# A change to a kernel

A Trainium2 kernel in raw Bass. Each change is traced through the code before it is run; then its result is given, and at the end why.

## The inputs

From the reference program:

~~~python
D_MODEL = 1024
BATCH = 1
SEQ = 2048
DEPTH = 2
DEC_BATCH = 8
DEC_SEQ = 1
PAST_LEN = 512
PAGE_SIZE = 128
N_A = DEPTH // 2
N_B = DEPTH - N_A
H_A = 4
DK_A = D_MODEL // 2 // H_A
DV_A = D_MODEL // H_A
DK_TOT = H_A * DK_A
DV_TOT = H_A * DV_A
GATE_RANK = 16
GATE_TAU = 16.0
GLA_CHUNK = 64
GLA_IN = 2 * DK_TOT + 2 * DV_TOT + GATE_RANK
HD_B = 64
H_B = D_MODEL // HD_B
D_B = H_B * HD_B
KV_OUT = 2 * D_B + H_B
Q_BLOCK = 128
EPS = 1e-6
kernel_name = "yoco_gla_fox_decoder_step"
_drawn_inputs = setup_inputs
def setup_inputs(seed: int = 0) -> dict:
    key = jax.random.key(seed)
    ks = jax.random.split(key, 32)
    f32 = jnp.float32
    n_pages = PAST_LEN // PAGE_SIZE
    used = DEC_BATCH * n_pages
    n_pool = used + (used + 3) // 4
    nrm = lambda k, shape, s: jax.random.normal(k, shape, f32) * s
    page_table = jax.random.permutation(ks[0], n_pool)[:used].reshape(DEC_BATCH, n_pages).astype(jnp.int32)
    return {
        "x_prompt": nrm(ks[1], (BATCH, SEQ, D_MODEL), 1.0),
        "x_sample": nrm(ks[2], (DEC_BATCH, DEC_SEQ, D_MODEL), 1.0),
        "c_prompt": nrm(ks[3], (BATCH, D_MODEL), 1.0),
        "c_sample": nrm(ks[4], (DEC_BATCH, D_MODEL), 1.0),
        "state_gla": nrm(ks[5], (N_A, DEC_BATCH, H_A, DK_A, DV_A), 1.0),
        "cache_k": nrm(ks[6], (n_pool, PAGE_SIZE, H_B, HD_B), 1.0),
        "cache_v": nrm(ks[7], (n_pool, PAGE_SIZE, H_B, HD_B), 1.0),
        "cache_logf": jax.nn.log_sigmoid(3.5 + nrm(ks[8], (n_pool, PAGE_SIZE, H_B), 1.5)),
        "page_table": page_table,
        "ada_w": nrm(ks[9], (DEPTH, D_MODEL, 3 * D_MODEL), 0.5 * D_MODEL ** -0.5),
        "ada_b": nrm(ks[10], (DEPTH, 3 * D_MODEL), 0.02),
        "gla_w_in": nrm(ks[11], (N_A, D_MODEL, GLA_IN), D_MODEL ** -0.5),
        "gla_w_g2": nrm(ks[12], (N_A, GATE_RANK, DK_TOT), GATE_RANK ** -0.5),
        "gla_b_g": nrm(ks[13], (N_A, DK_TOT), 0.1),
        "gla_onorm": 1.0 + nrm(ks[14], (N_A, DV_A), 0.02),
        "gla_w_out": nrm(ks[15], (N_A, DV_TOT, D_MODEL), DV_TOT ** -0.5),
        "kv_ada_w": nrm(ks[16], (D_MODEL, 2 * D_MODEL), 0.5 * D_MODEL ** -0.5),
        "kv_ada_b": nrm(ks[17], (2 * D_MODEL,), 0.02),
        "w_kv": nrm(ks[18], (D_MODEL, KV_OUT), D_MODEL ** -0.5),
        "b_f": jax.random.uniform(ks[19], (H_B,), f32, 1.0, 6.0),
        "k_norm": 1.0 + nrm(ks[20], (HD_B,), 0.02),
        "fox_w_in": nrm(ks[21], (N_B, D_MODEL, 2 * D_B), D_MODEL ** -0.5),
        "q_norm": 1.0 + nrm(ks[22], (N_B, HD_B), 0.02),
        "fox_w_out": nrm(ks[23], (N_B, D_B, D_MODEL), D_B ** -0.5),
    }
def setup_inputs(seed=0):
    import zlib
    import numpy as np
    out = dict(_drawn_inputs(seed))
    spreads = {}
    factors = {'cache_logf': 3.871, 'gla_onorm': 8.0, 'k_norm': 2.93, 'q_norm': 8.0}
    for name, (base, spread) in spreads.items():
        noise = np.random.default_rng([zlib.crc32(name.encode()), seed]).standard_normal(out[name].shape)
        drawn = base * np.exp(spread * noise) if base else spread * noise
        out[name] = __import__('jax').numpy.asarray(drawn.astype(out[name].dtype))
    for name, factor in factors.items():
        out[name] = (out[name] * factor).astype(out[name].dtype)
    return out
~~~

## The kernel

This version passes the check below. Parts that the changes do not touch are left out, as marked.

~~~python
from contextlib import ExitStack
import concourse.bass as bass
from concourse import mybir
P = 128
NB = 512
F32 = mybir.dt.float32
F32R = mybir.dt.float32r
BF16 = mybir.dt.bfloat16
I32 = mybir.dt.int32
ALU = mybir.AluOpType
ACT = mybir.ActivationFunctionType
AX = mybir.AxisListType
ds = bass.ds
# ... lines 14 to 22 left out
    g.ident = g.keep("ident", [P, P], F32)
    g.ident16 = g.keep("ident16", [P, P], BF16)
    g.eps = g.keep("eps", [P, 1], F32)
    g.one = g.keep("one", [P, 1], F32)
# ... lines 27 to 45 left out
def modulation_phase(nc, g):
    D, K, NC = g.D, g.K, g.NS + 1
# ... lines 48 to 55 left out
    with ExitStack() as st:
        sb = lambda n, s, d=F32: st.enter_context(nc.sbuf_tensor(n, s, d))
# ... lines 58 to 75 left out
        with nc.Block() as block:
            @block.sync
            def _(sp):
# ... lines 79 to 88 left out
                at = 0
# ... lines 90 to 207 left out
def projection_phase(nc, g, name, x_rows, x_sample, shift_block, scale_block, plan, loads=(), gate=None):
    D, K, T, NT, NS, NC = g.D, g.K, g.T, g.NT, g.NS, g.NS + 1
    HD = g.HD
    UB = NT + 1
    ROUNDS = NT // LINES
    NG = T // NB
# ... lines 214 to 220 left out
    with ExitStack() as st:
        sb = lambda n, s, d=F32: st.enter_context(nc.sbuf_tensor(f"{name}_{n}", s, d))
        sem = lambda n: g.sem(f"{name}_{n}")
# ... lines 224 to 357 left out
        with nc.Block() as block:
# ... lines 359 to 557 left out
            def _(dve):
# ... lines 559 to 588 left out
                def evacuate(p, j, t):
# ... lines 590 to 614 left out
                    if p.kind == "headnorm":
# ... lines 616 to 624 left out
                        dve.tensor_tensor(split(out), split(ps), r.unsqueeze(2).broadcast_to([rows, heads, HD]),
                                          ALU.mult).then_inc(dve_chain, 1)
                        dve.wait_ge(dve_chain, c + 3)
                        dve.tensor_tensor(split(out), split(out),
                                          p.norm[0:rows, :].unsqueeze(1).broadcast_to([rows, heads, HD]),
                                          ALU.mult).then_inc(evac_done, 1)
                    if p.kind == "logf":
# ... lines 632 to 634 left out
                        dve.scalar_tensor_tensor(a, x, -1.0, x, ALU.mult, ALU.max).then_inc(dve_chain, 1)
                        dve.wait_ge(helped, hn + 1)
                        dve.scalar_tensor_tensor(out, x, 0.0, a, ALU.min, ALU.subtract).then_inc(dve_chain, 1)
# ... lines 638 to 652 left out
                for p in plan:
                    if p.kind == "headnorm" and p.scale is not None:
                        dve.tensor_scalar(p.norm, p.norm, p.scale, None, ALU.mult).then_inc(loads_fixed, 1)
# ... lines 656 to 678 left out
            def _(pool):
                def low(h, u):
                    t = XS * h + u
                    pool.wait_ge(hi_done, t + 1)
                    pool.tensor_tensor(h_lo[:, :, ds(t * P, P)], f_tile[u % 2].rearrange("p (k c) -> p k c", c=P),
                                       h_hi[:, :, ds(t * P, P)].bitcast(F32), ALU.subtract).then_inc(lo_done, 1)
# ... lines 685 to 695 left out
                pool.tensor_tensor(hs_lo[:, :, 0:NS], f_tile[0][:, 0:K * NS].rearrange("p (k c) -> p k c", c=NS),
                                   hs_hi[:, :, 0:NS].bitcast(F32), ALU.subtract).then_inc(lo_done, 1)
# ... lines 698 to 714 left out
def split_output_weight(act, dve, w_raw, w_hi, w_lo, w_loaded, hi_done, ready, K, row_scale=None, scaled=None):
# ... lines 716 to 722 left out
    if dve is not None:
        if row_scale is not None:
            dve.wait_ge(w_loaded, 16)
            for k in range(K):
                dve.tensor_scalar(w_raw[:, k, :], w_raw[:, k, :], row_scale[k], None, ALU.mult).then_inc(scaled, 1)
# ... lines 728 to 731 left out
def gla_phase(nc, g):
    D, K, NT, NS, HA, DV = g.D, g.K, g.NT, g.NS, g.HA, g.DV
    Q4, HALF = P // 4, P // 2
    NC = NS + 1
    with ExitStack() as st:
        sb = lambda n, s, d=F32: st.enter_context(nc.sbuf_tensor(f"gl_{n}", s, d))
        sem = lambda n: g.sem(f"gl_{n}")
# ... lines 739 to 752 left out
        S = sb("S", [P, HA, DV])
# ... lines 754 to 789 left out
        with nc.Block() as block:
            @block.sync
            def _(sp):
# ... lines 793 to 799 left out
                def load_sg(c):
                    sp.dma_start(sg[:, :], g.sg_gla[ds(c * P, P), :]).then_inc(sg_loaded, 16)
                def load_v(c):
                    sp.dma_start(v[:, :], g.v_gla[ds(c * P, P), :]).then_inc(v_loaded, 16)
                def store_x1(c):
                    sp.dma_start(g.x1[ds(c * P, P), :], y[:, :]).then_inc(x1_stored, 16)
                def step(c, first, last):
# ... lines 807 to 815 left out
                    sp.dma_start(x[:, :], g.i.x_prompt[0, ds(c * P, P), :]).then_inc(x_loaded, 16)
# ... lines 817 to 824 left out
                sp.dma_start(gate[:, :], g.mods[0:1, G0:G0 + D].broadcast_to([P, D])).then_inc(gate_loaded, 16)
# ... lines 826 to 833 left out
                def load_s(s):
# ... lines 835 to 838 left out
                    sp.dma_start(v_all[u], g.v_gla_s[s:s + 1, :].broadcast_to([P, HA * DV])).then_inc(v_all_loaded[u], 16)
# ... lines 840 to 853 left out
            def _(pe):
                def attend(c):
                    pe.wait_ge(att_in_ready, c + 1)
                    for hh in range(HA):
                        a = ps_att[:, hh * P:(hh + 1) * P]
                        pe.matmul(a, k_far[:, hh, :], q_far[:, hh, :], start=True, stop=False, skip_group_check=True)
                        for i in range(2):
                            lo = slice(2 * i * Q4, (2 * i + 1) * Q4)
                            hi = slice((2 * i + 1) * Q4, (2 * i + 2) * Q4)
# ... lines 863 to 933 left out
            def _(act):
# ... lines 935 to 952 left out
                def norm_scale(c, rows=P):
# ... lines 954 to 958 left out
                    act.activation(ln_ms[0:rows, :], stats[0:rows, :], ACT.Ln, scale=1.0 / DV,
                                   bias=g.eps[0:rows, :]).then_inc(stat_chain, 1)
# ... lines 961 to 987 left out
            def _(dve):
# ... lines 989 to 1015 left out
                def mask(c):
                    dve.wait_ge(att_full, c + 1)
                    dve.tensor_tensor(att[:, :, :], ps_att[:, :].rearrange("p (h c) -> p h c", c=P),
                                      g.keep_le[:, :].unsqueeze(1).broadcast_to([P, HA, P]), ALU.mult).then_inc(att_ready, 1)
# ... lines 1020 to 1033 left out
                def low(c):
                    for a in range(2):
                        dve.wait_ge(oT_hi_done, 2 * c + a + 1)
                        dve.tensor_tensor(oT_lo[:, 4 * a:4 * a + 4, :], ps_oT[a], oT_hi[:, 4 * a:4 * a + 4, :].bitcast(F32),
                                          ALU.subtract).then_inc(oT_lo_done, 1)
# ... lines 1039 to 1080 left out
                for s in range(NS):
# ... lines 1082 to 1087 left out
                    for hh in range(HA):
                        cols, at = slice(hh * DV, (hh + 1) * DV), hh * NS + s
# ... lines 1090 to 1092 left out
                    for hh in range(HA):
                        cols, at = slice(hh * DV, (hh + 1) * DV), hh * NS + s
# ... lines 1095 to 1100 left out
                dve.tensor_tensor(oT_lo[:, :, 0:NS], g.bank[4][:, 0:K * NS].rearrange("p (k c) -> p k c", c=NS),
                                  oT_hi[:, :, 0:NS].bitcast(F32), ALU.subtract).then_inc(oT_lo_done, 2)
# ... lines 1103 to 1115 left out
def fox_projections(nc, g):
    with ExitStack() as st:
# ... lines 1118 to 1121 left out
        projection_phase(nc, g, "fox", g.x1, g.x1_s, g.mod_fox, g.mod_fox + g.K, plan,
                         [(norm, g.i.q_norm[0:1, :].broadcast_to([P, g.HD]))])
def attention_phase(nc, g):
    T, NT, HD, HB, NG = g.T, g.NT, g.HD, g.HB, g.T // NB
    R = NB // P
    exp_units = [(G, i) for G in range(NG) for i in range(R * G + R)]
    UN = len(exp_units)
    units_to = lambda G: R * (G + 1) * (G + 2) // 2
    PAIRS = HB // 2
    PG = g.PAGES
# ... lines 1132 to 1140 stand in the diff
                  21: (NEXT, "turn", 2, 0), 23: (NEXT, "m_row", 0, 0), 25: (NEXT, "turn", 2, 1),
                  26: (OWN, "sum", 2, 0), 28: (OWN, "spread", 2, 0), 30: (NEXT, "m_row", 1, 0),
                  32: (NEXT, "turn", 3, 0), 35: (NEXT, "turn", 3, 1), UN: (NEXT, "m_row", 2, 0)}
    def slots_with(*whose):
        slots, n_turn = [[] for _ in range(UN + 1)], 0
        for e, (who, (kind, a, b)) in max_slots:
            if who in whose:
                slots[e].append((who, kind, a, b, e + AHEAD - (UN if who == NEXT else 0)))
                if e + 1 == len(max_slots) or (a, b) in ((R * G + R - 1, G) for G in range(NG)):
# ... lines 1150 to 1156 left out
    for f in [("turn", 0, 0), ("turn", 0, 1), ("turn", 1, 0)] + ahead[0:2] + [("turn", 1, 1)] + ahead[2:4] + \
            [("m_max", 0, 0), ("turn", 2, 0)] + ahead[4:6] + [("m_row", 0, 0)] + ahead[6:8] + [("turn", 2, 1)] + ahead[8:12] + \
            [("m_max", 1, 0), ("turn", 3, 0)] + ahead[12:15] + [("m_row", 1, 0)] + ahead[15:18] + [("turn", 3, 1)] + \
            ahead[18:24] + [("m_max", 2, 0), ("m_row", 2, 0)]:
        first_slots.append((OWN,) + f + ((n_max if f[0] == "max" else FIRST),))
        n_max += f[0] == "max"
        FIRST += f[0] in ("turn", "m_row")
    start_slots, AT_START = slots_with(OWN, NEXT)
    mid_slots, EACH = slots_with(LAST, OWN, NEXT)
    end_slots, _ = slots_with(LAST, OWN)
# ... lines 1167 to 1172 stand in the diff
        sem = lambda n: g.sem(f"at_{n}")
        rows = [sb(f"{n}_rows", [P, NT, P]) for n in "qk"]
# ... lines 1175 to 1181 stand in the diff
        p_sum = [sb(f"p_sum{s}", [P, 2, NB]) for s in range(2)]
# ... lines 1183 to 1189 stand in the diff
        table = sb("table", [1, g.NS * PG], I32)
        half = [slice(0, HD), slice(HD, P)]
        lf, F, in_tile = v[0][0:HB, :, :], v[1][0:HB, :, :], hi[1][1][0:HB, :].bitcast(F32).rearrange("p (t c) -> p t c", c=P)
        f_parts = hi[0][1][0:HB, :], lo[0][1][0:HB, :]
        totals, tile_ones = sb("totals", [HB, NT]), sb("tile_ones", [HB, NT])
        logf_turned, logf_kept, sums_made, sums_stored = sem("logf_turned"), sem("logf_kept"), sem("sums_made"), sem("sums_stored")
        sum_masks = sem("sum_masks")
# ... lines 1197 to 1202 stand in the diff
        st_full, p_ready, p_used, p_added = sem("st_full"), sem("p_ready"), sem("p_used"), sem("p_added")
        o_copied, spread_ready = sem("o_copied"), sem("spread_ready")
        o_stored = [sem(f"o_stored{s}") for s in range(2)]
        table_loaded, lf_loaded = sem("table_loaded"), sem("lf_loaded")
# ... lines 1207 to 1210 left out
        pair_of = lambda b: bank(b, 2).rearrange("p (a c) -> p a c", a=2)
        bank_st, bank_max, bank_o, bank_turn = (0, 2), 4, bank(6), bank(7)
# ... lines 1213 to 1238 left out
            with eng.Fori(0, PAIRS // 2 - 1) as j:
                step(j, 1)
                step(j + 1, 0)
            step(PAIRS // 2 - 1, 1)
# ... lines 1243 to 1251 stand in the diff
        with nc.Block() as block:
            @block.sync
            def _(sp):
                def load_rows(j, u):
                    for tile, src in zip(rows, (g.q_fox, g.k_rows)):
                        sp.dma_start(tile[:, :, :], src.rearrange("(t p) n -> p t n", p=P)[:, :, ds((2 * j + u) * P, P)])\
                            .then_inc(rows_loaded, 16)
                def load_v(j, u):
                    sp.dma_start(v[u][:, :, :], g.v_rows.rearrange("(t p) n -> p t n", p=P)
                                 [:, :, ds((2 * j + u) * P, P)]).then_inc(v_loaded[u], 16)
                def load_f(j, u):
# ... lines 1263 to 1268 stand in the diff
                def filler(j, u, base, kind, G, b, n):
                    if kind != "m_row":
                        return
                    sp.wait_ge(turn_used, base + n + 1 + 1)
                    for a in range(2):
                        for row, src in ((0, m_hi), (1, m_lo)):
                            at = a * HD + row
                            sp.dma_start(more[0][u][at:at + 1, G * NB:(G + 1) * NB].bitcast(F32)
                                         .rearrange("a (r c) -> a r c", c=P), src[a * R:(a + 1) * R, :].bitcast(F32))\
# ... lines 1278 to 1284 stand in the diff
                    sp.dma_start(g.lf_pages[:, w, ds((2 * j + u) * HB, HB)],
                                 g.i.cache_logf[ds(number, 1)].rearrange("a s h -> (a s) h")).then_inc(lf_loaded, 16)
                    sp.wait_ge(page_done, PG * (2 * j + u) + w + 1)
                    sp.dma_start(page[w % 2][:, :], g.i.cache_k[ds(number, 1)].rearrange("a s h d -> (a s) (h d)"))\
                        .then_inc(page_loaded[w % 2], 16)
                def step(j, u):
                    is_more = not is_last(j, u)
                    if is_more:
                        nxt = following(j, u)
                        sp.wait_ge(turn_full, before(j, u))
                        load_rows(*nxt)
                        sp.wait_ge(max_full, UN * (2 * j + u) + AHEAD + 1)
                        if is_first(j, u):
                            sp.wait_ge(cleared, len(clears))
                        load_f(*nxt)
                        load_v(*nxt)
# ... lines 1301 to 1306 stand in the diff
                            elif kind != "sum":
                                filler(*whose(who, j, u), before(j, u), kind, a, b, n)
                        if e in (page_at[1], page_at[3]):
                            load_page(j, u, 2 + (e == page_at[3]))
                        if is_more and e in (page_at[5], page_at[7]):
                            load_page(*nxt, (e == page_at[7]) * 1)
                sp.dma_start(table[:, :], g.i.page_table.rearrange("(a b) n -> a (b n)", a=1)).then_inc(table_loaded, 16)
                load_rows(0, 0)
                load_q_sample(0, 0)
                sp.wait_ge(sums_made, 5)
                load_v(0, 0)
# ... lines 1318 to 1324 stand in the diff
                    filler(0, 0, 0, kind, a, b, n)
                sp.wait_ge(table_loaded, 16)
                load_page(0, 0, 0)
                load_page(0, 0, 1)
                run_steps(sp, step)
                for who, kind, a, b, n in tail_slots:
                    if kind == "spread":
                        store_o(PAIRS // 2 - 1, 1, AFTER, a, n)
                sp.wait_ge(lf_loaded, 16 * g.NS * PG)
                for s in range(2):
                    sp.wait_ge(o_stored[s], 16 * (PAIRS * NG // 2 + 1))
            @block.tensor
            def _(pe):
# ... lines 1338 to 1341 left out
                def two_heads(bank_at, cols, left, right, l_cols, r_cols, first, last):
                    for a in range(2):
                        mm = pe.matmul(bank(bank_at + a)[:, cols], left[half[a], l_cols], right[half[a], r_cols],
                                       start=first, stop=last, skip_group_check=True)
                    return mm
                def turn(j, u, base, a, b, n, at=bank_turn, spare=0):
                    if (a, b) == (0, 0):
                        pe.wait_ge(rows_loaded, 32 * (2 * j + u) + 32)
                    pe.wait_ge(turn_used, base + n + 1 - spare)
                    for r in range(R):
                        mm = pe.transpose(at[:, r * P:(r + 1) * P], rows[b][:, R * a + r, :], g.ident[:, :])
# ... lines 1353 to 1368 stand in the diff
                    pe.matmul(at[0:2 * R, 0:P], m[:, :], g.ident[:, :], start=True, stop=True).then_inc(turn_full, 1)
                def sums(j, u, base, G, n):
                    pe.wait_ge(p_added, UN * (2 * j + u) + units_to(G) + PT)
                    pe.wait_ge(turn_used, base + n + 1)
                    for r in range(R):
                        for a in range(2):
                            mm = pe.matmul(bank_turn[:, 2 * r + a:2 * r + a + 1], p_sum[G % 2][:, a, r * P:(r + 1) * P], ones[:, :],
                                           start=True, stop=True)
                    mm.then_inc(turn_full, 1)
# ... lines 1378 to 1388 stand in the diff
                def logits(j, u, e):
                    G, i = exp_units[e]
                    skip = max(0, i - R * G) * P
                    keys, queries, cols = slice(i * P, (i + 1) * P), slice(G * NB + skip, (G + 1) * NB), slice(skip, NB)
                    b = bank_st[e % 2]
                    two_heads(b, cols, hi[1][u], hi[0][u], keys, queries, i < R * G, False)
                    two_heads(b, cols, hi[1][u], lo[0][u], keys, queries, False, False)
                    two_heads(b, cols, lo[1][u], hi[0][u], keys, queries, False, False)
                    two_heads(b, cols, more[1][u], more[0][u], keys, queries, False, True).then_inc(st_full, 1)
                def weigh_v(j, u, e):
# ... lines 1399 to 1404 left out
                    pe.wait_ge(p_ready, UN * h + e + 1 + 2)
# ... lines 1406 to 1419 left out
                def unit(j, u, e):
# ... lines 1421 to 1427 left out
                    for at, t, c, n in maxes:
                        if c == t // R:
                            max_wait(*at, t, c, n)
# ... lines 1431 to 1433 left out
                    for at, t, c, n in maxes:
                        if c != t // R:
                            max_wait(*at, t, c, n)
# ... lines 1437 to 1462 left out
                pe.wait_ge(max_done, AHEAD + 1)
                pe.wait_ge(turn_used, FIRST + 1)
# ... lines 1465 to 1468 left out
            def _(act):
                def filler(j, u, base, kind, a, b, n, at=bank_turn):
# ... lines 1471 to 1473 left out
                    act.activation(hi[b][u][:, a * NB:(a + 1) * NB], at, ACT.Copy).then_inc(turn_hi, 1)
                def exponential(j, u, e):
# ... lines 1476 to 1478 left out
                    act.wait_ge(st_full, UN * h + e + 1)
                    act.wait_ge(p_used, UN * h + e + 1)
                    act.wait_ge(p_added, UN * h + e + 1)
                    act.activation(p_tile[e % PT][:, :, skip:NB], pair_of(bank_st[e % 2])[:, :, skip:NB], ACT.Exp)\
                       .then_inc(p_ready, 1)
                def copy_o(j, u, G):
                    h = 2 * j + u
                    act.wait_ge(p_used, UN * h + units_to(G) + PT)
                    if G >= 2 or not is_first(j, u):
                        act.wait_ge(turn_used, use_done("spread", j, u, G - 2) + 1)
                    act.activation(o_raw[G % 2][:, :], bank_o, ACT.Copy).then_inc(o_copied, 1)
                def step(j, u):
                    for e in range(UN + 1):
                        if e < UN:
                            exponential(j, u, e)
                        for who, kind, a, b, n in slots_of(j, u)[e]:
                            filler(*whose(who, j, u), before(j, u), kind, a, b, n)
                        for G in range(NG):
                            if units_to(G) == e:
# ... lines 1498 to 1504 stand in the diff
            @block.vector
            def _(dve):
                def filler(j, u, base, kind, a, b, n, at=lambda n: bank_max, turn_at=lambda n: bank_turn):
                    h = 2 * j + u
                    if kind == "turn":
                        dve.wait_ge(turn_hi, 2 * NG * h + 2 * a + b + 1)
                        cols = slice(a * NB, (a + 1) * NB)
                        dve.tensor_tensor(lo[b][u][:, cols], turn_at(n), hi[b][u][:, cols].bitcast(F32), ALU.subtract)\
                           .then_inc(turn_used, 1)
                    if kind == "max":
                        t, c = a, b
                        w = min(NB, (t + 1) * P - c * NB)
# ... lines 1517 to 1524 stand in the diff
                        dve.tensor_reduce(m[:, :].rearrange("p (a r) -> p a r", a=2), chunk_max[:, :, :, 0:G + 1], AX.X, ALU.max)\
                           .then_inc(m_ready, 1)
                    if kind == "m_row":
                        G = a
# ... lines 1529 to 1531 left out
                        dve.tensor_scalar(m_hi[:, :], src, -1.0, None, ALU.mult).then_inc(m_chain, 1)
                        dve.wait_ge(m_chain, NG * h + G + 1)
                        dve.scalar_tensor_tensor(m_lo[:, :], src, -1.0, m_hi[:, :].bitcast(F32), ALU.mult, ALU.subtract)\
                           .then_inc(turn_used, 1)
                def score_page(j, u, n):
# ... lines 1537 to 1539 left out
                    if n % 2 == 0:
                        dve.wait_ge(page_loaded[w % 2], 32 * h + 16 * (w // 2) + 16)
                        dve.tensor_tensor(page[w % 2][:, :], page[w % 2][:, :], q_sample[u][:, :], ALU.mult).then_inc(page_prod, 1)
                    else:
                        dve.wait_ge(page_prod, PG * h + w + 1)
                        dve.tensor_reduce(g.scores[:, w, ds(h * HB, HB)], page[w % 2][:, :].rearrange("p (h d) -> p h d", d=HD),
                                          AX.X, ALU.add).then_inc(page_done, 1)
                def invert(j, u, base, G, n):
                    h, s = 2 * j + u, G % 2
# ... lines 1549 to 1562 stand in the diff
                    elif kind == "spread":
                        finish(j, u, base, a, n)
                    else:
                        filler(j, u, base, kind, a, b, n)
                def step(j, u):
                    for e in range(UN + 1):
# ... lines 1569 to 1572 left out
                def forget_sums():
# ... lines 1574 to 1580 left out
                    dve.tensor_tensor_scan(flat(F), flat(in_tile), flat(lf), 0.0, ALU.mult, ALU.add).then_inc(sums_made, 1)
# ... lines 1582 to 1588 left out
                    dve.tensor_scalar(f_parts[0], flat(F), -1.0, None, ALU.mult).then_inc(sums_made, 1)
# ... lines 1590 to 1592 left out
                dve.sem_inc(turn_used, 1)
                dve.sem_inc(max_done, 1)
# ... lines 1595 to 1597 left out
                for s in range(2):
                    dve.sem_inc(o_stored[s], 16)
# ... lines 1600 to 1606 left out
            def _(pool):
# ... lines 1608 to 1615 left out
                def add(j, u, e):
# ... lines 1617 to 1623 left out
                    pool.wait_ge(p_ready, UN * h + e + 1 + 2)
                    if i == 0:
                        pool.tensor_tensor(p_sum[s][:, :, :], p_tile[e % PT][:, :, :],
                                           zero[:, :].unsqueeze(2).broadcast_to([P, 2, NB]), ALU.add).then_inc(p_added, 1)
# ... lines 1628 to 1630 left out
                    else:
                        pool.wait_ge(p_added, UN * h + e + PT)
# ... lines 1633 to 1638 left out
                pool.wait_ge(cleared, len(clears))
                run_steps(pool, step)
def sample_attention(nc, g):
    NS, HB, HD, D, PG = g.NS, g.HB, g.HD, g.D, g.PAGES
    S = PG * P
    STRIP = P // PG
    AHEAD = 5
    with ExitStack() as st:
        sb = lambda n, s, d=F32: st.enter_context(nc.sbuf_tensor(f"sa_{n}", s, d))
        sem = lambda n: g.sem(f"sa_{n}")
# ... lines 1649 to 1653 left out
        F, totals = sb("F", [P, PG, P]), sb("totals", [P, PG])
        in_page, ones = sb("in_page", [P, PG, P]), sb("ones", [P, PG])
# ... lines 1656 to 1662 left out
        v_loaded = [[sem(f"v_loaded{a}_{half}") for half in range(2)] for a in range(AHEAD)]
# ... lines 1664 to 1670 left out
        def load_pages(eng, b, half):
            if b >= AHEAD:
                eng.wait_ge(v_used, b - AHEAD + 1)
            for s in range(half * PG // 2, (half + 1) * PG // 2):
                number = eng.value_load(table[0:1, PG * b + s:PG * b + s + 1], min_val=0, max_val=g.POOL - 1)
                eng.dma_start(v_page[b % AHEAD][s][:, :], g.i.cache_v[ds(number, 1)].rearrange("a s h d -> (a s) (h d)"))\
                   .then_inc(v_loaded[b % AHEAD][half], 16)
        with nc.Block() as block:
# ... lines 1679 to 1697 left out
            def _(pool):
                pool.memset(in_page[:, :, :], 1.0).then_inc(masks, 1)
                pool.memset(ones[:, :], 1.0).then_inc(masks, 1)
# ... lines 1701 to 1711 left out
                for s in range(PG):
                    pool.wait_ge(pads, 3 + NS + s)
                    pool.affine_select(out=own_head[:, :].rearrange("p (h d) -> p h d", d=HD),
                                       in_=own_head[:, :].rearrange("p (h d) -> p h d", d=HD),
                                       compare_op=ALU.not_equal, fill=1.0, base=-STRIP * s,
                                       pattern=[[-1, HB], [0, HD]], channel_multiplier=1).then_inc(pads, 1)
# ... lines 1718 to 1720 left out
            def _(pe):
# ... lines 1722 to 1730 left out
                def weigh(b):
                    for half in range(2):
                        pe.wait_ge(v_loaded[b % AHEAD][half], 16 * PG // 2 * (b // AHEAD + 1))
# ... lines 1734 to 1757 left out
            def _(dve):
# ... lines 1759 to 1762 left out
                dve.tensor_tensor(q_row[:, :], q_row[:, :], k_row[:, :], ALU.mult).then_inc(chain, 1)
                dve.wait_ge(chain, 1)
                dve.tensor_reduce(logit[:, S:S + 1], q_row[:, :], AX.X, ALU.add).then_inc(chain, 1)
                dve.wait_ge(chain, 2)
                flat = lambda a: a[:, :, :].rearrange("p n c -> p (n c)")
                dve.tensor_tensor_scan(flat(F), flat(in_page), g.bank[0][:, 0:S], 0.0, ALU.mult, ALU.add).then_inc(chain, 1)
                dve.wait_ge(chain, 3)
                dve.tensor_tensor_scan(totals[:, :], ones[:, :], F[:, :, P - 1], 0.0, ALU.mult, ALU.add).then_inc(chain, 1)
                dve.wait_ge(chain, 4)
                dve.tensor_tensor(pages(logit), g.bank[1][:, 0:S].rearrange("p (n c) -> p n c", c=P), F[:, :, :],
                                  ALU.subtract).then_inc(chain, 1)
                dve.wait_ge(chain, 5)
                dve.tensor_tensor(pages(logit)[:, 1:, :], pages(logit)[:, 1:, :],
                                  totals[:, 0:PG - 1].unsqueeze(2).broadcast_to([P, PG - 1, P]), ALU.subtract).then_inc(chain, 1)
# ... lines 1777 to 1779 left out
                dve.tensor_tensor(logit[:, S:S + 1], logit[:, S:S + 1], lf_row[:, :], ALU.subtract).then_inc(chain, 1)
                dve.wait_ge(chain, 8)
                dve.tensor_reduce(m[:, :], logit[:, :], AX.X, ALU.max).then_inc(chain, 1)
                dve.wait_ge(chain, 9)
                dve.tensor_scalar(logit[:, :], logit[:, :], m[:, :], None, ALU.subtract).then_inc(chain, 1)
# ... lines 1785 to 1788 left out
                dve.tensor_scalar(logit[:, :], logit[:, :], share[:, :], None, ALU.mult).then_inc(chain, 1)
# ... lines 1790 to 1795 left out
                dve.tensor_tensor(heads(v_new[:, :]), heads(v_new[:, :]),
                                  p_new[:, :].unsqueeze(2).broadcast_to([NS, HB, HD]), ALU.mult).then_inc(o_chain, 1)
# ... lines 1798 to 1810 left out
def output_phase(nc, g):
    D, K, NT, NS = g.D, g.K, g.NT, g.NS
    NG, R, UNITS = g.T // NB, NB // P, NT + 1
# ... lines 1814 to 1816 left out
    with ExitStack() as st:
        sb = lambda n, s, d=F32: st.enter_context(nc.sbuf_tensor(f"out_{n}", s, d))
        sem = lambda n: g.sem(f"out_{n}")
# ... lines 1820 to 1839 left out
        with nc.Block() as block:
            @block.sync
            def _(sp):
# ... lines 1843 to 1870 left out
                sp.dma_start(gate[:, :], g.mods[0:1, G0:G0 + D].broadcast_to([P, D])).then_inc(gates_loaded, 16)
# ... lines 1872 to 1933 left out
            def _(dve):
                def gate_o(n):
                    if n == SAMPLE:
                        dve.wait_ge(s_turned, 1)
                        dve.tensor_tensor(og_s[:, :], g.bank[0][:, 0:K * NS], sg_sT[:, :], ALU.mult).then_inc(og_ready, 1)
                    else:
                        u, cols = tile_cols(n)
                        dve.wait_ge(o_loaded[u], 32 * (tile_of(n) // R // 2) + 32)
                        dve.tensor_tensor(oT[u][:, :, cols], oT[u][:, :, cols], sgT[u][:, :, cols], ALU.mult).then_inc(og_ready, 1)
                def low(n):
# ... lines 1944 to 1946 left out
                    if n == SAMPLE:
                        dve.tensor_tensor(og_lo[n % 2][:, 0:K * NS], og_s[:, :], og_hi[n % 2][:, 0:K * NS].bitcast(F32),
                                          ALU.subtract).then_inc(lo_done, 1)
# ... lines 1950 to 1967 left out
                for k in range(K):
                    dve.wait_ge(w_hi_done, k + 1)
                    dve.tensor_tensor(w_lo[:, k, :], w_raw[:, k, :], w_hi[:, k, :].bitcast(F32), ALU.subtract).then_inc(w_ready, 1)
# ... lines 1971 to 1981 left out
def build(nc, inp, out):
    with ExitStack() as ctx:
# ... lines 1984 to 1987 left out
        def sem(name):
            sems.append(nc.alloc_semaphore(name))
            return sems[-1]
        g.sem = sem
# ... lines 1992 to 1998 left out
        g.T, g.D = inp.x_prompt.shape[1:]
# ... lines 2000 to 2002 left out
        g.POOL, g.PAGE, g.HB, g.HD = inp.cache_k.shape
# ... lines 2004 to 2007 left out
        T, D, NS, K = g.T, g.D, g.NS, g.K
        dram = lambda n, s: nc.dram_tensor(n, s, F32, kind="Internal").ap()
# ... lines 2010 to 2014 left out
        g.logf_all = g.keep("logf_all", [P, g.NT * g.HB], F32)
        g.logf_s = g.keep("logf_s", [NS, g.HB], F32)
        QK = g.HA * g.DK
        g.qT, g.kT, g.bT = dram("qT", (QK, T)), dram("kT", (QK, T)), dram("bT", (QK, T))
        g.v_gla, g.sg_gla = dram("v_gla", (T, g.HA * g.DV)), dram("sg_gla", (T, g.HA * g.DV))
        c = g.HA * NS
        g.qT_s, g.kT_s, g.aT_s = dram("qT_s", (P, c)), dram("kT_s", (P, c)), dram("aT_s", (P, c))
# ... lines 2022 to 2028 stand in the diff
        run(make_constants)
        run(modulation_phase)
        run(gla_projections)
        run(gla_phase)
# ... lines 2033 to 2040 left out
def kernel(x_prompt, x_sample, c_prompt, c_sample, state_gla, cache_k, cache_v, cache_logf, page_table, ada_w,
# ... lines 2042 to 2048 left out
    def load(name, a):
        arrays[f"in_{name}"] = a = np.ascontiguousarray(a)
        return nc.dram_tensor(f"in_{name}", a.shape, mybir.dt.from_np(a.dtype), kind="ExternalInput").ap()
    def store(name, shape):
        shapes[name] = shape
        return nc.dram_tensor(f"out_{name}", shape, F32, kind="ExternalOutput").ap()
# ... lines 2055 to 2095 left out
~~~

## The check

Each version is built for the chip and then run in the instruction-level simulator with its race detector on. The run must end, and the outputs must be finite and agree with the reference within bounds. A version can fail by a data race, a semaphore race, a deadlock, NaN or inf, wrong values, a read of memory that it has not written, or a refusal by the build. The simulator fills memory that was never written with NaN and refuses most reads of bytes that still belong to an earlier tile. The race detector takes semaphore waits and drains, with what follows from them, as order. Queue order serves between TensorE's matmuls and transposes, except in the row-tile case below; on another engine it does not order a compute instruction's write after an earlier compute instruction's read, whatever the distance. It also counts as data races, when nothing orders them, two engines on one PSUM bank and 32-partition quadrant, reads included; two matmuls from different row tiles of one tiling mode into one bank and quadrant; and two Pool instructions in which different Q7 cores both read or both write the same 16 partitions, the cores being counted from each operand's start partition. A wait on an engine's compute instruction covers its earlier compute instructions. Most reads of SBUF or PSUM bytes last written under another tensor's name are refused, padding included.

## Change 1, to the kernel above

~~~diff
--- before.py
+++ after.py
@@ -1132,9 +1132,10 @@
     assert PG == 4 and PAIRS == g.NS and PAIRS % 2 == 0
     OWN, NEXT, LAST = 0, 1, 2
     maxima_of = lambda G: [("max", t, c) for t in range(R * G, R * G + R) for c in range(G + 1)]
+    last_maxima = [("max", t, c) for c in range(NG) for t in range(T // P - R, T // P)]
     ahead = [f for G in range(NG - 1) for f in maxima_of(G)]
     AHEAD = len(ahead)
-    max_slots = list(enumerate([(OWN, f) for f in maxima_of(NG - 1)] + [(NEXT, f) for f in ahead]))
+    max_slots = list(enumerate([(OWN, f) for f in last_maxima] + [(NEXT, f) for f in ahead]))
     turn_slots = {2: (LAST, "sum", 3, 0), 4: (LAST, "spread", 3, 0), 6: (OWN, "sum", 0, 0), 8: (OWN, "spread", 0, 0),
                   9: (NEXT, "turn", 0, 0), 11: (NEXT, "turn", 0, 1), 13: (NEXT, "turn", 1, 0), 14: (OWN, "sum", 1, 0),
                   16: (OWN, "spread", 1, 0), 17: (OWN, "m_row", 3, 0), 18: (NEXT, "turn", 1, 1),
@@ -1167,6 +1168,7 @@
     tail_slots = [(LAST,) + f[1:4] + (n,) for n, f in enumerate(f for f in turn_slots.values() if f[0] == LAST)]
     AT_END = sum(f[1] in ("sum", "spread", "m_row") for slot in end_slots for f in slot)
     page_at = (1, 5, 10, 15, 20, 27, 33, 38)
+    f_slots = (R, 2 * R, 3 * R, 4 * R)
     PT = 5
     with ExitStack() as st:
         sb = lambda n, s, d=F32: st.enter_context(nc.sbuf_tensor(f"at_{n}", s, d))
@@ -1175,7 +1177,8 @@
         hi = [[sb(f"{n}T_hi{u}", [P, T], F32R) for u in range(2)] for n in "qk"]
         lo = [[sb(f"{n}T_lo{u}", [P, T], F32R) for u in range(2)] for n in "qk"]
         more = [[sb(f"{n}_more{u}", [P, T], F32R) for u in range(2)] for n in "qk"]
-        pick_f = sb("pick_f", [P, P], F32R)
+        f_wide = sb("f_wide", [P, 2, T])
+        max_zero = sb("max_zero", [P, 1])
         ones, zero = sb("ones", [P, 1]), sb("zero", [P, 1])
         v = [sb(f"v{u}", [P, NT, P]) for u in range(2)]
         p_tile = [sb(f"p{s}", [P, 2, NB]) for s in range(PT)]
@@ -1183,7 +1186,8 @@
         chunk_max = sb("chunk_max", [P, 2, R, NG])
         m = sb("m", [P, 2 * R])
         m_hi, m_lo = sb("m_hi", [2 * R, P], F32R), sb("m_lo", [2 * R, P], F32R)
-        o_raw, spread, o = ([sb(f"{n}{s}", [P, NB]) for s in range(2)] for n in ("o_raw", "spread", "o"))
+        o_raw = [sb(f"o_raw{s}", [P, NB]) for s in range(2)]
+        spread, o = sb("spread", [P, NB]), sb("o", [P, NB])
         share = [sb(f"share{s}", [P, 2 * R]) for s in range(2)]
         q_sample = [sb(f"q_sample{u}", [P, g.D]) for u in range(2)]
         page = [sb(f"page{w}", [P, g.D]) for w in range(2)]
@@ -1197,6 +1201,8 @@
         cleared = sem("cleared")
         rows_loaded, f_loaded = sem("rows_loaded"), sem("f_loaded")
         v_loaded = [sem(f"v_loaded{u}") for u in range(2)]
+        f_wide_loaded = [sem(f"f_wide_loaded{c}") for c in range(NG)]
+        max_chain = sem("max_chain")
         turn_full, turn_hi, turn_used = sem("turn_full"), sem("turn_hi"), sem("turn_used")
         max_full, max_done, m_ready, m_chain = sem("max_full"), sem("max_done"), sem("m_ready"), sem("m_chain")
         m_stored = sem("m_stored")
@@ -1243,9 +1249,7 @@
         def more_clears(u):
             return [(more[b][u][:, :].bitcast(F32), 0.0) for b in range(2)] + \
                    [(more[b][u][rows_, :].bitcast(F32), 1.0) for b in range(2) for rows_ in (slice(0, 4), slice(HD, HD + 4))]
-        clears = [(ones[:, :], 1.0), (zero[:, :], 0.0), (pick_f[:, :].bitcast(F32), 0.0)]
-        clears += [(pick_f[at:at + 4, :].bitcast(F32), 1.0) for at in (0, HD)]
-        clears += [(pick_f[at:at + 2, :].bitcast(F32), 0.0) for at in (0, HD)]
+        clears = [(ones[:, :], 1.0), (zero[:, :], 0.0)]
         clears += more_clears(0)
         CLEARED = len(clears)
         clears += more_clears(1)
@@ -1263,6 +1267,10 @@
                     for a in range(2):
                         sp.dma_start(more[1][u][a * HD + 2:a * HD + 4, :].bitcast(F32),
                                      g.f_both[ds(4 * (2 * j + u) + 2 * a, 2), :]).then_inc(f_loaded, 16)
+                def load_f_wide(j, u, c):
+                    sp.dma_start(f_wide[:, :, c * NB:(c + 1) * NB],
+                                 g.F[ds(2 * (2 * j + u), 2), c * NB:(c + 1) * NB].rearrange("(o a) t -> o a t", o=1)
+                                 .broadcast_to([P, 2, NB])).then_inc(f_wide_loaded[c], 16)
                 def load_q_sample(j, u):
                     sp.dma_start(q_sample[u][:, :], g.q_fox_s[ds(2 * j + u, 1), :].broadcast_to([P, g.D]))\
                         .then_inc(q_sample_loaded[u], 16)
@@ -1278,7 +1286,7 @@
                                 .then_inc(m_stored, 16)
                 def store_o(j, u, base, G, n):
                     sp.wait_ge(turn_used, base + n + 1 + 1)
-                    sp.dma_start(g.o_foxT[ds((2 * j + u) * P, P), G * NB:(G + 1) * NB], o[G % 2][:, :])\
+                    sp.dma_start(g.o_foxT[ds((2 * j + u) * P, P), G * NB:(G + 1) * NB], o[:, :])\
                       .then_inc(o_stored[G % 2], 16)
                 def load_page(j, u, w):
                     number = sp.value_load(table[0:1, ds(PG * (2 * j + u) + w, 1)], min_val=0, max_val=g.POOL - 1)
@@ -1301,6 +1309,9 @@
                         sp.wait_ge(page_done, PG * (2 * j + u) + 2)
                         load_q_sample(*nxt)
                     for e in range(UN + 1):
+                        if is_more and e in f_slots:
+                            sp.wait_ge(max_done, UN * (2 * j + u) + AHEAD + R * f_slots.index(e) + R + 1)
+                            load_f_wide(*nxt, f_slots.index(e))
                         for who, kind, a, b, n in slots_of(j, u)[e]:
                             if kind == "spread":
                                 store_o(*whose(who, j, u), before(j, u), a, n)
@@ -1318,7 +1329,10 @@
                 both = g.f_both.rearrange("(h a) t -> h a t", a=2)
                 for a, part in enumerate(f_parts):
                     sp.dma_start(both[:, a, :], part.bitcast(F32)).then_inc(sums_stored, 16)
-                sp.wait_ge(sums_stored, 32)
+                sp.dma_start(g.F, F.rearrange("p t c -> p (t c)")).then_inc(sums_stored, 16)
+                sp.wait_ge(sums_stored, 48)
+                for c in range(NG):
+                    load_f_wide(0, 0, c)
                 sp.wait_ge(cleared, CLEARED)
                 load_f(0, 0)
                 for who, kind, a, b, n in first_slots:
@@ -1353,16 +1367,14 @@
                     mm.then_inc(turn_full, 1)
                 def max_wait(j, u, t, c, n, spare=0):
                     h = 2 * j + u
-                    if (t, c) == (0, 0):
-                        pe.wait_ge(f_loaded, 32 * h + 32)
                     if t % R == 0 and c == 0:
                         pe.wait_ge(turn_hi, 2 * NG * h + 2 * (t // R) + 2)
                     pe.wait_ge(max_done, UN * h + n + 1 - spare)
                 def maxima(j, u, t, c, at=bank_max):
                     w = min(NB, (t + 1) * P - c * NB)
                     keys, diagonal = slice(c * NB, c * NB + w), c == t // R
-                    two_heads(at, slice(0, w), hi[0][u], hi[1][u], slice(t * P, (t + 1) * P), keys, not diagonal, False)
-                    two_heads(at, slice(0, w), pick_f, more[1][u], slice(0, P), keys, False, True).then_inc(max_full, 1)
+                    two_heads(at, slice(0, w), hi[0][u], hi[1][u], slice(t * P, (t + 1) * P), keys, not diagonal, True)\
+                        .then_inc(max_full, 1)
                 def m_row(j, u, base, G, n, at=bank_turn, spare=0):
                     pe.wait_ge(m_ready, NG * (2 * j + u) + G + 1 + 1)
                     pe.wait_ge(turn_used, base + n + 1 - spare)
@@ -1378,11 +1390,13 @@
                 def spread_out(j, u, base, G, n):
                     pe.wait_ge(spread_ready, NG * (2 * j + u) + G + 1)
                     for r in range(R):
-                        mm = pe.transpose(bank_turn[:, r * P:(r + 1) * P], spread[G % 2][:, r * P:(r + 1) * P], g.ident[:, :])
+                        mm = pe.transpose(bank_turn[:, r * P:(r + 1) * P], spread[:, r * P:(r + 1) * P], g.ident[:, :])
                     mm.then_inc(turn_full, 1)
                 def logits_wait(j, u, e):
                     h = 2 * j + u
                     G, i = exp_units[e]
+                    if e == 0:
+                        pe.wait_ge(f_loaded, 32 * h + 32)
                     if i == 0:
                         pe.wait_ge(m_stored, 64 * (NG * h + G) + 64 + 64)
                     pe.wait_ge(p_ready, UN * h + e + 1)
@@ -1498,7 +1512,7 @@
                                 copy_o(j, u, G)
                 act.sem_inc(p_ready, 2)
                 act.sem_inc(o_copied, 1)
-                act.wait_ge(sums_stored, 32)
+                act.wait_ge(sums_stored, 48)
                 for who, kind, a, b, n in first_slots:
                     filler(0, 0, 0, kind, a, b, n, first_turn(n))
                 run_steps(act, step)
@@ -1517,8 +1531,12 @@
                         if t % R == 0 and c == 0:
                             dve.wait_ge(m_ready, NG * h + t // R + 1)
                         dve.wait_ge(max_full, UN * h + n + 1)
-                        dve.tensor_reduce(chunk_max[:, :, t % R, c], pair_of(at(n))[:, :, 0:w], AX.X, ALU.max)\
-                           .then_inc(max_done, 1)
+                        dve.wait_ge(f_wide_loaded[c], 16 * h + 16)
+                        dve.tensor_copy(max_zero[:, :], g.eps[:, :])
+                        for a in range(2):
+                            op = dve.tensor_tensor_reduce(pair_of(at(n))[:, a, 0:w], pair_of(at(n))[:, a, 0:w], f_wide[:, a, c * NB:c * NB + w],
+                                                          1.0, -3.0e38, ALU.subtract, ALU.max, chunk_max[:, a, t % R, c:c + 1])
+                        op.then_inc(max_done, 1)
                     if kind == "m_max":
                         G = a
                         dve.wait_ge(max_done, UN * h + units_to(G) + 1)
@@ -1549,14 +1567,14 @@
                     dve.wait_ge(turn_full, base + n + 1)
                     dve.reciprocal(share[s][:, :], bank_turn[:, 0:2 * R]).then_inc(turn_used, 1)
                     dve.wait_ge(turn_used, base + n + 1 + 1)
-                    dve.tensor_copy(spread[s][:, :].rearrange("p (r d) -> p r d", d=HD),
+                    dve.tensor_copy(spread[:, :].rearrange("p (r d) -> p r d", d=HD),
                                     share[s][:, :].unsqueeze(2).broadcast_to([P, 2 * R, HD])).then_inc(spread_ready, 1)
                 def finish(j, u, base, G, n):
                     h, s = 2 * j + u, G % 2
                     dve.wait_ge(turn_full, base + n + 1)
                     dve.wait_ge(o_copied, NG * h + G + 1 + 1)
-                    dve.wait_ge(o_stored[s], 16 * (NG // 2 * h + G // 2) + 16)
-                    dve.tensor_tensor(o[s][:, :], o_raw[s][:, :], bank_turn, ALU.mult).then_inc(turn_used, 1)
+                    dve.wait_ge(o_stored[1 - s], 16 * (NG // 2 * h + (G + 1) // 2) + 16)
+                    dve.tensor_tensor(o[:, :], o_raw[s][:, :], bank_turn, ALU.mult).then_inc(turn_used, 1)
                 def turn_op(j, u, base, kind, a, b, n):
                     if kind == "sum":
                         invert(j, u, base, a, n)
@@ -2022,7 +2040,7 @@
         g.v_gla_s, g.sg_gla_s = dram("v_gla_s", (NS, g.HA * g.DV)), dram("sg_gla_s", (NS, g.HA * g.DV))
         g.x1, g.x1_s = dram("x1", (T, D)), dram("x1_s", (NS, D))
         g.q_fox, g.sg_foxT, g.o_foxT = dram("q_fox", (T, D)), dram("sg_foxT", (D, T)), dram("o_foxT", (D, T))
-        g.f_both = dram("f_both", (2 * g.HB, T))
+        g.f_both, g.F = dram("f_both", (2 * g.HB, T)), dram("F", (g.HB, T))
         g.k_rows, g.v_rows = (a[0].rearrange("t h d -> t (h d)") for a in (out.k_prompt, out.v_prompt))
         g.o_fox_s = dram("o_fox_s", (NS, D))
         g.q_fox_s, g.sg_fox_sT = dram("q_fox_s", (NS, D)), dram("sg_fox_sT", (P, K * NS))
~~~

### Trace

1. Hunks in order.
 - `last_maxima` lists the last q group chunk-major (c outer, t inner).
 - `f_slots` is (4, 8, 12, 16).
 - `pick_f` goes. `f_wide` [P,2,T] and `max_zero` [P,1] come in.
 - `spread` and `o` become single buffers.
 - New semaphores are `f_wide_loaded[c]` and `max_chain`.
 - `clears` loses the pick_f entries.
 - `load_f_wide` is added, and SP calls it at `f_slots` and at the start.
 - F is also stored to DRAM `g.F`; `sums_stored` rises from 32 to 48.
 - `maxima` drops the pick_f matmul, and the `f_loaded` wait moves to `logits_wait`.
 - The DVE max becomes a `tensor_copy` into `max_zero` plus two `tensor_tensor_reduce`.
 - `finish` waits on `o_stored[1 - s]`.

2. Does the new order break a count? NG=4, R=4, so AHEAD=4+8+12=24 and UN=40. OWN takes e=0..15 with n=24..39, NEXT takes e=16..39 with n=0..23. The group still begins at (12,0), where the `turn_hi` and `m_ready` waits fire, and ends at (15,3), where the m_max test `(R*G + R - 1, G)` matches. The counts hold.

3. Can a load of `f_wide` overwrite a chunk still in use? At e=4 SP waits `max_done` for 40h+24+0+4+1=40h+29. One unit is the initial `sem_inc`, so n=27 is done: (12..15, c=0), the last use of chunk 0 in this head. At e=8, 12 and 16 the values are 33, 37 and 41, covering n=31, 35 and 39. The next head's first use of chunk 0 is at e=16 and waits 16(h+1)+16 on `f_wide_loaded[0]`. Only one load per chunk is outstanding, so no other increment can meet that wait. SP at e=4 needs DVE work of e=3 only, and the loads and stores DVE needs by then were issued earlier. Closed, with no cycle.

4. Is the content right? `g.F` rows 2h and 2h+1 match `f_both` rows 4h+2a for head 2h+a. `f_parts[0]` is -F, which was added through pick_f; now F is subtracted. `sums_made` at 5 precedes the store, and SP waits 48 before `load_f_wide`, so all three 16-unit increments are in. ACT also waits 48 before writing over the aliases. The sign and the order agree.

5. Who now covers `ones` and the `more` clears? SP waits `CLEARED` (2+4=6) before `load_f(0,0)`, and PE waits `f_loaded` at logits e=0, ahead of `sums`. Maxima read no `more` any longer. Lines placing the prefetched logits are left out. The printed `p_ready` value with two initial units means that logits 0 and 1 need no exponential.

6. Single `spread`: `invert(G)` waits `turn_full` of sums(G). PE issues those after the transposes of G-1, and the Trainium skill says that matmuls complete in program order, so the read is finished. Single `o`: G=0 waits `o_stored[1]` at 32h+16; G=1 `o_stored[0]` at 32h+32; G=2 `o_stored[1]` at 32h+32; G=3 `o_stored[0]` at 32h+48. Each equals the initial 16 plus 16 per store of that parity so far. The preceding store is covered each time.

7. Operands of the new reduce: in0 and out are PSUM fp32, in1 is SBUF fp32, the accumulator output is [P,1] in SBUF. Only one tensor input is in PSUM, as the skill's PSUM page requires, and the output has 4-byte elements. In-place equal ranges are the same elements. PE reuses the bank after `max_done`, carried by the second reduce and so covering the first. The a=0 and a=1 ops touch different banks and different `chunk_max` elements. The op max starts from -3.0e38, which is finite.

8. Space in bytes per partition: rows 16384; hi, lo and more 98304; f_wide 16384; v 16384; p_tile 20480; p_sum 8192; chunk_max, m, m_hi and m_lo 1184; o_raw, spread and o 8192; share 64; q_sample 8192; page 8192; small ones about 270. That is about 202220. The limit is about 208 KiB, about 212,800, leaving about 10,600 for the kept tensors. The shapes of several of them are left out, so no refusal can be derived.

9. `dve.tensor_copy(max_zero[:, :], g.eps[:, :])` carries no increment, and every max trip writes the same 4 bytes per partition. Is copy n ordered after copy n-1? In a steady step, PE waits `max_done` for UN*h+n+1, that is max n-1 done, before giving `max_full` n+1. DVE waits for that `max_full`, so copy n follows copy n-1. Ordered there.

10. Does the same chain exist at the start? `max_wait` and `maxima` take `spare` and `at`, and the DVE filler takes `at=lambda n: ...`: the first maxima spread over several bank pairs. The value waited for is `n + 1 - spare`. With spare=1, PE unit n proves only max n-2 done. `first_slots` has `ahead[0:2]`, then runs such as `ahead[18:24]`, with no turn between their members. For n=19 the DVE waits are `max_full` 20 and `f_wide_loaded[c]` 16, and neither follows max 18. Copy 18 and copy 19 then write `max_zero` with no semaphore between them. The exact spare in the call lies in left-out lines, but `pe.wait_ge(max_done, AHEAD + 1)` after the start phase fits more than one pair in use.

11. Can DVE queue order serve instead? The check takes semaphore waits and drains as order and grants queue order between TensorE instructions. The skill warns that the per-op DRAIN on the Vector engine is not a visibility fence. The earlier `tensor_reduce` wrote a different `chunk_max` element from one max to the next, and the `m_ready` wait at each q group guarded their reuse, so it did not need that chain; the copy into one fixed cell does. `max_chain`, which could have carried it, is declared and never incremented or waited on.

12. Weighing: loads, counts, the sign, the single buffers and deadlock all close. What stays open is the write-after-write on `max_zero` in the start phase, on every schedule where the spare is at least 1. It is harmless in value, since nothing reads `max_zero`, so wrong values are not expected. Should the checker accept two in-order DVE writes, the version would likely pass. The forecast is a data race on `max_zero`, with moderate confidence.

Verdict before the run: it fails with a data race (chance of passing: 42 in 100).

### Result

The version failed with a data race.

~~~text
RaceCondition: Single-core race (core 0)
WRITE(at_max_zero) without proper synchronization with prior op WRITE(at_max_zero) which is DVE instruction #1771, but this WRITE is only synchronized with DVE instructions through #1768.
Prior Instruction I-17215 : DVE TensorCopy wait:S[at_f_wide_loaded0]>=16 out=[dt.float32@at_max_zero_set:[[1, 128], [1, 1]]] in=[dt.float32@eps_set:[[1, 128], [1, 1]]] 
Current Instruction I-17220 : DVE TensorCopy wait:S[at_f_wide_loaded0]>=16 out=[dt.float32@at_max_zero_set:[[1, 128], [1, 1]]] in=[dt.float32@eps_set:[[1, 128], [1, 1]]] 
~~~

## Trying a fix

Step 10 found this. I-17215 and I-17220 are two `tensor_copy` writes of `at_max_zero`; the earlier is DVE #1771, while the later is synchronized only through #1768. Nothing printed reads the cell, so removing the copy cures it without adding a needless `max_chain` wait.

~~~diff
--- before.py
+++ after.py
@@ -1533,5 +1533,4 @@
                         dve.wait_ge(max_full, UN * h + n + 1)
                         dve.wait_ge(f_wide_loaded[c], 16 * h + 16)
-                        dve.tensor_copy(max_zero[:, :], g.eps[:, :])
                         for a in range(2):
                             op = dve.tensor_tensor_reduce(pair_of(at(n))[:, a, 0:w], pair_of(at(n))[:, a, 0:w], f_wide[:, a, c * NB:c * NB + w],
~~~

With the copy gone, consecutive maxima write different `chunk_max` elements and their own PSUM banks; reuse of a bank still waits for `max_done`, and the `f_wide_loaded` wait now guards the first reduce. No count or space total changes. The remaining risk is a fault that the copy race hid: the moved `f_loaded` wait, the single `o` and `spread`, or the reduce itself. The traced counts for these close, so a pass is more likely. Chance of passing: 77 in 100.

The patched version passed the check.

The run confirms that removing the copy cures the race; the patched version was not run on a chip. It adds no order and gives up one dead write of the change. `max_zero` and `max_chain` stay declared but unused, and both could go. The forecast's "their own PSUM banks" fits at most the start: in the loop `at=lambda n: bank_max` gives every maximum the same pair, ordered by `max_done`.

## Why change 1 failed

The rule, as the check applies it, is that queue order on DVE does not order two writes of the same bytes; a semaphore wait or a drain has to.
Before the change `tensor_reduce` wrote a different chunk_max element from one max to the next, and the `m_ready` wait at each q group guarded their reuse.
A chip would not be harmed: every copy stores the same eps value and no printed line reads `max_zero`.

The trace in hindsight. The trace's forecast was right, and for the right cause. Steps 9 to 11 decided it.
Step 5 is false in "`CLEARED` (2+4=6)". `more_clears(0)` has 2 zero fills and 4 one fills, so CLEARED is 2+6=8; the ordering conclusion stands.
Step 10 had to assume spare = 1, since the call lines are left out; the result supports a spare of at least 1 there. Its example, n = 18 and 19, has c = 0 and c = 1, so it is not the reported pair, whose waits both name chunk 0.
The patched version keeps the chunk loads, the sign, the single `spread` and `o` and the reduce operands, which settles those doubts for the simulator. It also settles space, left open in step 8, since it builds with every declaration of the failing version in place.

To carry over. When a change adds a DVE write to one fixed scratch cell inside a pipelined step, check that a semaphore wait or a drain, or what follows from them, orders each write after the previous one, above all in a start phase whose waits are loosened by a spare count, even if nothing reads the cell. If nothing does, the write itself can go.
